# Feed-forward up-projection: moving one more pair of weight units from plain products to the seven-product scheme, with the start of that phase rescheduled

A Trainium2 kernel in raw Bass, reviewed for correctness before it was run.

## The reference

~~~python
import jax
import jax.numpy as jnp
from jax import lax
import numpy as np
D_MODEL = 1024
BATCH = 1
SEQ = 512
DEPTH = 2
HEAD_DIM = 64
N_HEADS_MIX = D_MODEL // HEAD_DIM
H_MOBA = N_HEADS_MIX // 4
H_NSA = N_HEADS_MIX // 2
H_SB = N_HEADS_MIX - H_MOBA - H_NSA
D_MIX = N_HEADS_MIX * HEAD_DIM
ROT_DIM = HEAD_DIM // 4
ROPE_THETA = 500000.0
Q_BLOCK = 128
MOBA_BLOCK = 256
MOBA_TOPK = 3
NSA_KV_HEADS = 2
NSA_GROUP = H_NSA // NSA_KV_HEADS
NSA_CMP_LEN = 32
NSA_CMP_STRIDE = 16
NSA_CMP_HIDDEN = 256
NSA_SLC_BLOCK = 64
NSA_SLC_TOPN = 16
NSA_WINDOW = 512
NSA_FORCE_SCORE = 1e4
MEM_TOKENS = 256
X_HEADS = 4
X_HEAD_DIM = D_MODEL // X_HEADS
D_FF = 2816
CONV_WIDTH = 3
MAX_POS_OFFSET = 4096
EPS = 1e-6
NEG = -1e30
PROJ_SIZES = (H_MOBA * HEAD_DIM,) * 3 + (H_NSA * HEAD_DIM,) + (NSA_KV_HEADS * HEAD_DIM,) * 6 + (3 * H_NSA,) + (H_SB * HEAD_DIM,) * 3
D_PROJ = sum(PROJ_SIZES)
kernel_name = 'hybrid_moba_nsa_stickbreaking_block'
def rms_norm(x, g):
    xf = x.astype(jnp.float32)
    y = xf * lax.rsqrt(jnp.mean(xf * xf, axis=-1, keepdims=True) + EPS)
    return (y * g.astype(jnp.float32)).astype(x.dtype)
def rope_partial(x, pos):
    half = ROT_DIM // 2
    inv_freq = ROPE_THETA ** (-jnp.arange(half, dtype=jnp.float32) / half)
    ang = pos.astype(jnp.float32)[:, None, :, None] * inv_freq
    cos = jnp.cos(ang).astype(x.dtype)
    sin = jnp.sin(ang).astype(x.dtype)
    x1 = x[..., :half]
    x2 = x[..., half:ROT_DIM]
    return jnp.concatenate([x1 * cos - x2 * sin, x2 * cos + x1 * sin, x[..., ROT_DIM:]], axis=-1)
def masked_softmax(s, mask):
    s = jnp.where(mask, s.astype(jnp.float32), NEG)
    return jax.nn.softmax(s, axis=-1) * mask
def heads(t, n):
    B, S, _ = t.shape
    return t.reshape(B, S, n, HEAD_DIM).transpose(0, 2, 1, 3)
def chunks_to_seq(o):
    nq, B, H, Q, D = o.shape
    return o.transpose(1, 2, 0, 3, 4).reshape(B, H, nq * Q, D)
def moba_attention(q, k, v):
    B, H, S, D = q.shape
    L = MOBA_BLOCK
    nb = -(-S // L)
    pad = nb * L - S
    kp = jnp.pad(k, ((0, 0), (0, 0), (0, pad), (0, 0))).reshape(B, H, nb, L, D)
    vp = jnp.pad(v, ((0, 0), (0, 0), (0, pad), (0, 0))).reshape(B, H, nb, L, D)
    k_mean = jnp.mean(kp, axis=3)
    kk = max(1, min(MOBA_TOPK, nb - 1))
    scale = D ** -0.5
    bi = jnp.arange(B)[:, None, None, None]
    hi = jnp.arange(H)[None, :, None, None]
    blk = jnp.arange(nb)
    def chunk(c):
        q0 = c * Q_BLOCK
        qpos = q0 + jnp.arange(Q_BLOCK)
        qc = lax.dynamic_slice_in_dim(q, q0, Q_BLOCK, axis=2)
        own = q0 // L
        gate = jnp.einsum('bhqd,bhnd->bhqn', qc, k_mean).astype(jnp.float32)
        gate = jnp.where(blk < own, gate, NEG)
        _, idx = lax.top_k(gate, kk)
        valid = idx < own
        k_sel = kp[bi, hi, idx]
        v_sel = vp[bi, hi, idx]
        s_sel = jnp.einsum('bhqd,bhqnld->bhqnl', qc, k_sel).reshape(B, H, Q_BLOCK, kk * L)
        m_sel = jnp.broadcast_to(valid[..., None], (B, H, Q_BLOCK, kk, L)).reshape(B, H, Q_BLOCK, kk * L)
        k_own = lax.dynamic_index_in_dim(kp, own, axis=2, keepdims=False)
        v_own = lax.dynamic_index_in_dim(vp, own, axis=2, keepdims=False)
        s_own = jnp.einsum('bhqd,bhld->bhql', qc, k_own)
        kpos = own * L + jnp.arange(L)
        m_own = jnp.broadcast_to(kpos[None, :] <= qpos[:, None], (B, H, Q_BLOCK, L))
        s = jnp.concatenate([s_sel, s_own], axis=-1) * scale
        m = jnp.concatenate([m_sel, m_own], axis=-1)
        p = masked_softmax(s, m).astype(v.dtype)
        p_sel = p[..., :kk * L].reshape(B, H, Q_BLOCK, kk, L)
        p_own = p[..., kk * L:]
        return jnp.einsum('bhqnl,bhqnld->bhqd', p_sel, v_sel) + jnp.einsum('bhql,bhld->bhqd', p_own, v_own)
    return chunks_to_seq(lax.map(chunk, jnp.arange(S // Q_BLOCK)))
def nsa_num_cmp(S):
    return (S - NSA_CMP_LEN) // NSA_CMP_STRIDE + 1
def nsa_compress(x, pe, w1, w2):
    B, G, S, D = x.shape
    nc = nsa_num_cmp(S)
    idx = np.arange(nc)[:, None] * NSA_CMP_STRIDE + np.arange(NSA_CMP_LEN)[None, :]
    blocks = (x[:, :, idx] + pe).reshape(B, G, nc, NSA_CMP_LEN * D)
    return jax.nn.gelu(blocks @ w1) @ w2
def nsa_overlap(S):
    nc = nsa_num_cmp(S)
    nsb = S // NSA_SLC_BLOCK
    cs = np.arange(nc) * NSA_CMP_STRIDE
    ce = cs + NSA_CMP_LEN
    bs = np.arange(nsb) * NSA_SLC_BLOCK
    be = bs + NSA_SLC_BLOCK
    ov = (cs[:, None] < be[None, :]) & (ce[:, None] > bs[None, :])
    return jnp.asarray(ov.astype(np.float32))
def nsa_attention(q, kc, vc, ks, vs, kw, vw, gates):
    B, H, S, D = q.shape
    G, R = NSA_KV_HEADS, NSA_GROUP
    nc = kc.shape[2]
    nsb = S // NSA_SLC_BLOCK
    topn = min(NSA_SLC_TOPN, nsb)
    SL = NSA_SLC_BLOCK
    cmp_end = jnp.asarray(np.arange(nc) * NSA_CMP_STRIDE + NSA_CMP_LEN - 1)
    overlap = nsa_overlap(S)
    ksb = ks.reshape(B, G, nsb, SL, D)
    vsb = vs.reshape(B, G, nsb, SL, D)
    kwp = jnp.pad(kw, ((0, 0), (0, 0), (NSA_WINDOW, 0), (0, 0)))
    vwp = jnp.pad(vw, ((0, 0), (0, 0), (NSA_WINDOW, 0), (0, 0)))
    scale = D ** -0.5
    bi = jnp.arange(B)[:, None, None, None]
    gi = jnp.arange(G)[None, :, None, None]
    jb = jnp.arange(nsb)
    def chunk(c):
        q0 = c * Q_BLOCK
        qpos = q0 + jnp.arange(Q_BLOCK)
        qg = lax.dynamic_slice_in_dim(q, q0, Q_BLOCK, axis=2).reshape(B, G, R, Q_BLOCK, D)
        gc = lax.dynamic_slice_in_dim(gates, q0, Q_BLOCK, axis=2).reshape(B, G, R, Q_BLOCK, 3)
        s_c = jnp.einsum('bgrqd,bgnd->bgrqn', qg, kc) * scale
        p_c = masked_softmax(s_c, cmp_end[None, :] <= qpos[:, None])
        o_c = jnp.einsum('bgrqn,bgnd->bgrqd', p_c.astype(vc.dtype), vc)
        imp = jnp.einsum('bgrqn,nj->bgqj', p_c, overlap)
        cur = (qpos // SL)[:, None]
        forced = (jb == 0) | (jb == cur) | (jb == cur - 1)
        imp = jnp.where(forced, NSA_FORCE_SCORE, imp)
        imp = jnp.where(jb <= cur, imp, NEG)
        _, sidx = lax.top_k(imp, topn)
        k_sel = ksb[bi, gi, sidx]
        v_sel = vsb[bi, gi, sidx]
        kpos = sidx[..., None] * SL + jnp.arange(SL)
        m_s = (kpos <= qpos[:, None, None])[:, :, None].reshape(B, G, 1, Q_BLOCK, topn * SL)
        s_s = jnp.einsum('bgrqd,bgqnld->bgrqnl', qg, k_sel).reshape(B, G, R, Q_BLOCK, topn * SL) * scale
        p_s = masked_softmax(s_s, m_s).reshape(B, G, R, Q_BLOCK, topn, SL)
        o_s = jnp.einsum('bgrqnl,bgqnld->bgrqd', p_s.astype(vs.dtype), v_sel)
        k_win = lax.dynamic_slice_in_dim(kwp, q0, Q_BLOCK + NSA_WINDOW, axis=2)
        v_win = lax.dynamic_slice_in_dim(vwp, q0, Q_BLOCK + NSA_WINDOW, axis=2)
        wpos = q0 - NSA_WINDOW + jnp.arange(Q_BLOCK + NSA_WINDOW)
        dlt = qpos[:, None] - wpos[None, :]
        m_w = (dlt >= 0) & (dlt < NSA_WINDOW) & (wpos >= 0)[None, :]
        s_w = jnp.einsum('bgrqd,bgkd->bgrqk', qg, k_win) * scale
        p_w = masked_softmax(s_w, m_w)
        o_w = jnp.einsum('bgrqk,bgkd->bgrqd', p_w.astype(vw.dtype), v_win)
        o = gc[..., 0:1] * o_c + gc[..., 1:2] * o_s + gc[..., 2:3] * o_w
        return o.reshape(B, H, Q_BLOCK, D)
    return chunks_to_seq(lax.map(chunk, jnp.arange(S // Q_BLOCK)))
def stick_breaking_attention(q, k, v):
    B, H, S, D = q.shape
    scale = D ** -0.5
    kpos = jnp.arange(S)
    def chunk(c):
        q0 = c * Q_BLOCK
        qpos = q0 + jnp.arange(Q_BLOCK)
        qc = lax.dynamic_slice_in_dim(q, q0, Q_BLOCK, axis=2)
        z = jnp.einsum('bhqd,bhkd->bhqk', qc, k).astype(jnp.float32) * scale
        causal = kpos[None, :] < qpos[:, None]
        sp = jnp.where(causal, jax.nn.softplus(z), 0.0)
        tail = lax.cumsum(sp, axis=3, reverse=True) - sp
        a = jnp.where(causal, jnp.exp(jax.nn.log_sigmoid(z) - tail), 0.0)
        return jnp.einsum('bhqk,bhkd->bhqd', a.astype(v.dtype), v)
    return chunks_to_seq(lax.map(chunk, jnp.arange(S // Q_BLOCK)))
def hybrid_mixer(h, pos, w_in, w_out, cmp_pe_k, cmp_pe_v, cmp_wk1, cmp_wk2, cmp_wv1, cmp_wv2):
    B, S, _ = h.shape
    proj = h @ w_in
    cuts = [int(c) for c in np.cumsum(PROJ_SIZES)[:-1]]
    (mq, mk, mv, nq, nkc, nvc, nks, nvs, nkw, nvw, ng, sq, sk, sv) = jnp.split(proj, cuts, axis=-1)
    o_moba = moba_attention(rope_partial(heads(mq, H_MOBA), pos), rope_partial(heads(mk, H_MOBA), pos), heads(mv, H_MOBA))
    nc = nsa_num_cmp(S)
    pos_end = pos[:, np.arange(nc) * NSA_CMP_STRIDE + NSA_CMP_LEN - 1]
    kc = rope_partial(nsa_compress(heads(nkc, NSA_KV_HEADS), cmp_pe_k, cmp_wk1, cmp_wk2), pos_end)
    vc = nsa_compress(heads(nvc, NSA_KV_HEADS), cmp_pe_v, cmp_wv1, cmp_wv2)
    gates = jax.nn.sigmoid(ng).reshape(B, S, H_NSA, 3).transpose(0, 2, 1, 3)
    o_nsa = nsa_attention(rope_partial(heads(nq, H_NSA), pos), kc, vc,
                          rope_partial(heads(nks, NSA_KV_HEADS), pos), heads(nvs, NSA_KV_HEADS),
                          rope_partial(heads(nkw, NSA_KV_HEADS), pos), heads(nvw, NSA_KV_HEADS), gates)
    o_sb = stick_breaking_attention(heads(sq, H_SB), heads(sk, H_SB), heads(sv, H_SB))
    o = jnp.concatenate([o_moba, o_nsa, o_sb], axis=1)
    return o.transpose(0, 2, 1, 3).reshape(B, S, D_MIX) @ w_out
def cross_attention(h, m, wq, wk, wv, wo):
    B, S, _ = h.shape
    M = m.shape[1]
    q = (h @ wq).reshape(B, S, X_HEADS, X_HEAD_DIM)
    k = (m @ wk).reshape(B, M, X_HEADS, X_HEAD_DIM)
    v = (m @ wv).reshape(B, M, X_HEADS, X_HEAD_DIM)
    s = jnp.einsum('bshd,bmhd->bhsm', q, k).astype(jnp.float32) * (X_HEAD_DIM ** -0.5)
    p = jax.nn.softmax(s, axis=-1).astype(v.dtype)
    o = jnp.einsum('bhsm,bmhd->bshd', p, v).reshape(B, S, D_MODEL)
    return o @ wo
def conv_ffn(h, w_up, conv_w, conv_b, w_down):
    u = h @ w_up
    a, b = u[..., :D_FF], u[..., D_FF:]
    a = lax.conv_general_dilated(a, conv_w[:, None, :].astype(a.dtype), window_strides=(1,),
                                 padding=[(CONV_WIDTH - 1, 0)], dimension_numbers=('NWC', 'WIO', 'NWC'),
                                 feature_group_count=D_FF) + conv_b
    return (jax.nn.gelu(a) * b) @ w_down
def setup_inputs(seed: int = 0) -> dict:
    key = jax.random.key(seed)
    ks = jax.random.split(key, 28)
    f32 = jnp.float32
    def w(k, shape, fan_in):
        return jax.random.normal(k, shape, f32) * fan_in ** -0.5
    def gain(k, n=D_MODEL):
        return 1.0 + 0.02 * jax.random.normal(k, (DEPTH, n), f32)
    x = jax.random.normal(ks[0], (BATCH, SEQ, D_MODEL), f32)
    mem = jax.random.normal(ks[1], (BATCH, MEM_TOKENS, D_MODEL), f32)
    offset = jax.random.randint(ks[2], (BATCH, 1), 0, MAX_POS_OFFSET, dtype=jnp.int32)
    positions = offset + jnp.arange(SEQ, dtype=jnp.int32)[None, :]
    cmp_in = NSA_CMP_LEN * HEAD_DIM
    return {
        'x': x,
        'mem': mem,
        'positions': positions,
        'norm_mix_pre': gain(ks[3]),
        'norm_mix_post': gain(ks[4]),
        'w_in': w(ks[5], (DEPTH, D_MODEL, D_PROJ), D_MODEL),
        'w_out': w(ks[6], (DEPTH, D_MIX, D_MODEL), D_MIX),
        'cmp_pe_k': 0.02 * jax.random.normal(ks[7], (DEPTH, NSA_CMP_LEN, HEAD_DIM), f32),
        'cmp_pe_v': 0.02 * jax.random.normal(ks[8], (DEPTH, NSA_CMP_LEN, HEAD_DIM), f32),
        'cmp_wk1': w(ks[9], (DEPTH, cmp_in, NSA_CMP_HIDDEN), cmp_in),
        'cmp_wk2': w(ks[10], (DEPTH, NSA_CMP_HIDDEN, HEAD_DIM), NSA_CMP_HIDDEN),
        'cmp_wv1': w(ks[11], (DEPTH, cmp_in, NSA_CMP_HIDDEN), cmp_in),
        'cmp_wv2': w(ks[12], (DEPTH, NSA_CMP_HIDDEN, HEAD_DIM), NSA_CMP_HIDDEN),
        'norm_x_pre': gain(ks[13]),
        'norm_x_post': gain(ks[14]),
        'norm_mem': gain(ks[15]),
        'x_wq': w(ks[16], (DEPTH, D_MODEL, D_MODEL), D_MODEL),
        'x_wk': w(ks[17], (DEPTH, D_MODEL, D_MODEL), D_MODEL),
        'x_wv': w(ks[18], (DEPTH, D_MODEL, D_MODEL), D_MODEL),
        'x_wo': w(ks[19], (DEPTH, D_MODEL, D_MODEL), D_MODEL),
        'norm_ffn_pre': gain(ks[20]),
        'norm_ffn_post': gain(ks[21]),
        'ffn_w_up': w(ks[22], (DEPTH, D_MODEL, 2 * D_FF), D_MODEL),
        'ffn_conv_w': w(ks[23], (DEPTH, CONV_WIDTH, D_FF), CONV_WIDTH),
        'ffn_conv_b': 0.01 * jax.random.normal(ks[24], (DEPTH, D_FF), f32),
        'ffn_w_down': w(ks[25], (DEPTH, D_FF, D_MODEL), D_FF),
    }
def reference(x, mem, positions, norm_mix_pre, norm_mix_post, w_in, w_out, cmp_pe_k, cmp_pe_v,
              cmp_wk1, cmp_wk2, cmp_wv1, cmp_wv2, norm_x_pre, norm_x_post, norm_mem,
              x_wq, x_wk, x_wv, x_wo, norm_ffn_pre, norm_ffn_post, ffn_w_up, ffn_conv_w, ffn_conv_b, ffn_w_down):
    h = x
    for l in range(DEPTH):
        a = rms_norm(h, norm_mix_pre[l])
        mix = hybrid_mixer(a, positions, w_in[l], w_out[l], cmp_pe_k[l], cmp_pe_v[l],
                           cmp_wk1[l], cmp_wk2[l], cmp_wv1[l], cmp_wv2[l])
        h = h + rms_norm(mix, norm_mix_post[l])
        a = rms_norm(h, norm_x_pre[l])
        m = rms_norm(mem, norm_mem[l])
        h = h + rms_norm(cross_attention(a, m, x_wq[l], x_wk[l], x_wv[l], x_wo[l]), norm_x_post[l])
        a = rms_norm(h, norm_ffn_pre[l])
        h = h + rms_norm(conv_ffn(a, ffn_w_up[l], ffn_conv_w[l], ffn_conv_b[l], ffn_w_down[l]), norm_ffn_post[l])
    return h
_drawn_inputs = setup_inputs
def setup_inputs(seed=0):
    import zlib
    import numpy as np
    out = dict(_drawn_inputs(seed))
    spreads = {}
    factors = {'norm_mix_post': 2.865,
     'cmp_pe_k': 8.0,
     'cmp_pe_v': 5.165,
     'norm_x_pre': 3.428,
     'norm_x_post': 3.253,
     'norm_ffn_pre': 3.031,
     'norm_ffn_post': 4.19,
     'ffn_conv_b': 8.0}
    for name, (base, spread) in spreads.items():
        noise = np.random.default_rng([zlib.crc32(name.encode()), seed]).standard_normal(out[name].shape)
        drawn = base * np.exp(spread * noise) if base else spread * noise
        out[name] = jnp.asarray(drawn.astype(out[name].dtype))
    for name, factor in factors.items():
        out[name] = (out[name] * factor).astype(out[name].dtype)
    return out
~~~

## The kernel before

This version passed the check below.

Parts that the change does not touch are left out, as marked.

~~~python
import numpy as np
import concourse.bass as bass
from concourse import mybir
from contextlib import ExitStack
F32 = mybir.dt.float32
F32R = mybir.dt.float32r
I32 = mybir.dt.int32
ACT = mybir.ActivationFunctionType
ALU = mybir.AluOpType
AX = mybir.AxisListType
P = 128
D = 1024
S = 512
T = S // P
KD = D // P
DEPTH = 2
HD = 64
NPROJ = 2840
FF = 2816
NF = FF // P
MEM = 256
EPS = 1e-6
NEG = -1e30
NCMP = 31
CMPP = 32
MQ, MK, MV = 0, 256, 512
NQ, NKC, NVC, NKS, NVS, NKW, NVW = 768, 1280, 1408, 1536, 1664, 1792, 1920
NG, SQ, SK, SV = 2048, 2072, 2328, 2584
RING = 2
UW = 2048
U_XK, U_OUT, U_XV, U_XQ, U_XO, U_UP, U_DOWN = 16, 20, 24, 28, 32, 36, 58
UNITS = 70
U_SEVEN, SEVENS = 42, 16
PLAIN = 3
HELD = 8
assert UNITS % RING == 0
IN_W = [512] * 5 + [280]
GROUPS = [(0, "moba"), (1, "moba"), (6, "sb"), (2, "sel"), (2, "cmp"), (2, "win"), (3, "sel"), (3, "cmp"), (3, "win"),
          (7, "sb"), (4, "sel"), (4, "cmp"), (4, "win"), (5, "sel"), (5, "cmp"), (5, "win")]
ITEMS = []
for g, (_, kind) in enumerate(GROUPS):
    if kind != "cmp":
        ITEMS += [(g, t) for t in range(T)]
    if kind == "win":
        ITEMS.insert(len(ITEMS) - 2, (g - 1, 0))
NI = len(ITEMS)
KIND = [GROUPS[g][1] for g, _ in ITEMS]
SOFT = [k not in ("cmp", "sb") for k in KIND]
LAST = [max(i for i in range(NI) if ITEMS[i][0] == g) for g in range(len(GROUPS))]
SCORED = [i for i in range(NI) if KIND[i] != "cmp"]
OT_ORDER = [m for m, kind in GROUPS if kind not in ("cmp", "sel")]
LAG_T, LAG_V = 4, 5
STEPS = NI + LAG_V
PROBS = 4
CMP_STEPS = [1, 2]
GATE_STEP = 6
FILL_STEPS = [4, 4, 5, 5, 6, 6, 7, 7, 8, 9, 9, 10, 11, 11, 12, 12, 13, 13, 14, 14,
              29, 30, 30, 31, 32, 32, 33, 33, 34, 34, 35, 35]
HI_STEPS = [-1, 0, 1, 3, 8, 9, 18, 21, 34, 35, 40, 43]
LO_STEPS = [-1, 0, 2, 4, 9, 10, 19, 22, 35, 36, 41, 44]
O_STEPS = {14: 0, 44: 1}
O_LO_STEPS = {24: 0, 46: 1}
BLOCKS = [("q", 0), ("k", 0), ("q", 1), ("k", 1), ("q", 6), ("k", 2), ("q", 2), ("k", 4), ("k", 5), ("q", 3),
          ("q", 7), ("k", 3), ("q", 4), ("q", 5)]
BLOCK_COL = {"q": [MQ, MQ + P, NQ, NQ + P, NQ + 2 * P, NQ + 3 * P, SQ, SQ + P],
             "k": [MK, MK + P, SK, SK + P, NKS, NKW]}
BLOCK_STEPS = 4
EARLY = [1792, 2048, 0, 768]
XLAG_T, XLAG_V = 3, 5
XPROBS = 5
XPIECES = {4 * head + 3 + XLAG_V + 2 * d: 2 * head + d for head in range(4) for d in range(2)}
XSTEPS = max(XPIECES) + 1
XEARLY = 2
XO_STEPS = {17: 1, 19: 2, 21: 0}
# ... lines 75 to 110 left out
ROWS_AT = (0, 16, 24)
# ... lines 112 to 114 left out
def pieces_ahead(inst):
    return 3 if inst else 4
def up_bank(jp, half):
    return 2 * (jp % 2) + 4 * half
PARTS = ("11", "s2", "s1", "12", "s3", "s4")
HI_PARTS = ("11", "s1", "s2", "12", "s4", "s3")
LO_PARTS = ("11", "s1", "12", "s3", "s4")
SUMS = ("s1", "s2", "s3", "s4")
# ... lines 123 to 145 left out
def build(nc, x, mem, positions, norm_mix_pre, norm_mix_post, w_in, w_out, cmp_pe_k, cmp_pe_v,
# ... lines 147 to 150 left out
    with ctx:
# ... lines 152 to 163 left out
        WL = region(RING * UW * 4)
# ... lines 165 to 167 left out
        X = region(2 * KD * S * 4 + CMPP * 4)
# ... lines 169 to 175 left out
        Y = region(T * NPROJ * 4)
# ... lines 177 to 186 left out
        R = region(T * D * 4)
# ... lines 188 to 197 left out
        V = region(1024)
# ... lines 199 to 201 left out
        M = region(2 * D * 4)
        m_lo = view("m_lo", [P, KD, MEM], F32R, M)
        gain_row_ffn = view("gain_row_ffn", [P, D], F32, M)
        W = region(32768 + 32)
# ... lines 206 to 254 left out
        banks = ctx.enter_context(nc.psum_tensor("banks", [P, 8 * 512], F32))
# ... lines 256 to 258 left out
        def signal(name, per_layer, start=0):
            s = Signal(ctx.enter_context(nc.semaphore(name)), per_layer, start)
            signals[name] = s
            return s
        def plain(name):
            return ctx.enter_context(nc.semaphore(name))
# ... lines 265 to 407 left out
        def shape_unit(flat, u):
# ... lines 409 to 411 left out
            if u >= U_DOWN:
                n = len(down_pieces(u - U_DOWN))
                return flat[:, 0:D * n].rearrange("p (k n) -> p k n", k=n)
            two = U_OUT <= u < U_XV or U_XV <= u < U_XQ or U_XO <= u < U_UP
            return flat.rearrange("p (k n) -> p k n", k=2 if two else 8)
        def whole(u, buf, ups):
            return ups[u - U_UP][:] if U_UP <= u < U_UP + 2 else buf[:, u % RING, :]
        def split_unit(u):
            return shape_unit(whole(u, w_hi, up_hi), u), shape_unit(whole(u, w_lo, up_lo), u)
# ... lines 421 to 439 left out
            at = place_of(w, part) % HELD
            return buf[:, at // 4, 512 * (at % 4):512 * (at % 4) + 512].rearrange("p (k n) -> p k n", n=P)
        def wait_spent(eng, l, w, part):
            if part == "22":
                wait_unit(eng, l, U_SEVEN + w)
            else:
                eng.wait_ge(part_spent.sem, part_spent.at(l, 3 + nth(PARTS, w, part)))
        def wait_place(eng, l, w, part):
            old = place_of(w, part) - HELD
            if old < -4:
                wait_unit(eng, l, U_SEVEN - 2)
            elif old < -1:
                eng.wait_ge(part_spent.sem, part_spent.at(l, old + 5))
            elif old == -1:
                wait_unit(eng, l, U_SEVEN - 1)
            else:
                wait_spent(eng, l, *part_at(old))
        def psum_21(w):
            return banks[:, 1024 * (2 * (w % 2) if w else 3):][:, 0:1024].rearrange("p (i n) -> p i n", i=2)[:, :, 256:512]
        def psum_s2(w):
            return banks[:, 1024 * (2 * (w % 2) + 1):][:, 0:1024].rearrange("p (i n) -> p i n", i=2)[:, :, 256:512]
        def by_halves(part):
            return part.rearrange("p (i k) n -> p i k n", i=2)
        def k_of(v):
            return v.rearrange("p i (k n) -> p i k n", n=P)
        def column(w, b):
            return 2 * PLAIN + 2 * (w // 2) + b
        def half_bank(w, name):
            return bank(4 * (w % 2) + ("c11", "c12", "c21", "c22").index(name), 256)
        def column_bank(half, b):
            return halves(banks[:, 2048 * half + 1024 * b:2048 * half + 1024 * b + 1024])[:, :, 0:256]
        def halves(v):
            return v.rearrange("p (i t) -> p i t", i=2)
        def tokens_of(v, i, j):
            return v[:, 4 * i:4 * i + 4, 256 * j:256 * j + 256]
        def place_free(u):
            return u - 1 if 2 <= u < 4 or U_UP + 2 <= u < U_UP + 4 else u + 1
        def load_first_gain(eng, l):
            eng.dma_start(vec_a[0:8, :], norm_mix_pre[l].rearrange("(k p) -> k p", p=P)).then_inc(gain_vec_landed.sem, 16)
# ... lines 479 to 508 left out
        def wait_out(eng, l, post, t):
            if t < 3:
                eng.wait_ge(out_psum.sem, out_psum.at(l, 3 * post + t + 1))
            else:
                wait_unit(eng, l, (U_XV, U_UP, UNITS)[post] - 1)
        def wait_xv(eng, l, b):
            if b < 3:
                eng.wait_ge(xv_psum.sem, xv_psum.at(l, b + 1))
            else:
                wait_unit(eng, l, U_XQ - 1)
        def wait_cols(eng, l, done, n, u, m):
            if m == 0:
                eng.wait_ge(done.sem, done.at(l, n + 1))
            else:
                wait_unit(eng, l, u)
# ... lines 524 to 634 left out
        def _(pool):
# ... lines 636 to 660 left out
            for l in range(DEPTH):
# ... lines 662 to 711 left out
                def part_low(w, part):
                    u = U_SEVEN + w
                    pool.wait_ge(piece_hi.sem, piece_hi.at(l, nth(HI_PARTS, w, part)))
                    hi, lo = part_of(w_hi, w, part), part_of(w_lo, w, part)
                    if part in ("11", "12"):
# ... lines 717 to 785 left out
        def _(act):
            count = [0]
            def link(ins):
                count[0] += 1
                ins.then_inc(act_chain, 1)
                act.wait_ge(act_chain, count[0])
            def rms_estimate(src, junk, c, done):
                link(act.activation(junk, src, ACT.Square, accum_out=sums[:, c:c + 1]))
                link(act.activation(est[:, c:c + 1], sums[:, c:c + 1], ACT.Ln, scale=1.0 / D, bias=eps_t[:]))
# ... lines 795 to 806 left out
            for l in range(DEPTH):
                def cast_halves(n):
                    plain_units = UNITS - SEVENS
                    while next_half[0] < min(2 * plain_units * l + plain_before(n), 2 * plain_units * DEPTH):
# ... lines 811 to 813 left out
                        if (half if at_l == 0 and u == 0 else not half):
                            act.wait_ge(raw_landed[u % RING], landed(at_l, u))
                            if u == U_DOWN:
                                wait_spent(act, at_l, SEVENS - 1, "s1")
                            elif u == U_DOWN + 1:
                                wait_unit(act, at_l, U_DOWN - 1)
# ... lines 820 to 824 left out
                        next_half[0] += 1
                def cast_to(n):
                    cast_halves(2 * n)
                if l == 0:
# ... lines 829 to 932 left out
                act.wait_ge(proj_act.sem, proj_act.at(l, 10))
                def copy_o(m, done, n):
                    act.wait_ge(done.sem, done.at(l, n))
                    inc(act.activation(oT[:, m, :], bank(6), ACT.Copy), oT_done)
                def exponentials(i):
# ... lines 938 to 1064 left out
                hi_pieces(2, range(KD, 2 * KD))
                cast_to(U_UP + 4)
                def g_parts(i):
                    k = down_pieces(i)
                    act.wait_ge(gT_done.sem, gT_done.at(l, k[-1] + 1))
                    if k[0] >= 4:
                        act.wait_ge(unit_used.sem, unit_used.at(l, U_DOWN if k[0] < 12 else U_DOWN + (k[-1] - 8) // 2 + 2))
                    inc(act.activation(down_parts(k[0], len(k))[0], gT[:, k[0]:k[-1] + 1, :], ACT.Copy), g_hi)
                def gelu_of(f):
                    act.wait_ge(conved.sem, conved.at(l, f + 1))
                    if f >= 3:
                        act.wait_ge(gT_done.sem, gT_done.at(l, f - 2))
                    inc(act.activation(gel[:, f % 3, :], conv[:, f % 3, 0:S], ACT.Gelu_apprx_tanh,
                                       bias=vecs[:, 130 + f:131 + f]), gelued)
                def token_high(i):
# ... lines 1080 to 1083 left out
                    if i == 3:
                        wait_unit(act, l, U_SEVEN - 1)
                    inc(act.activation(tok_hi[i][:], tok_sum[i][:], ACT.Copy), tok_hi_made)
                def part_high(w, part):
                    u = U_SEVEN + w
                    if part in ("11", "12", "22"):
                        act.wait_ge(raw_landed[u % RING], landed(l, u))
                        src = quarter(u, part != "11", part == "22")
                    else:
                        act.wait_ge(part_summed.sem, part_summed.at(l, nth(SUMS, w, part)))
                        src = s4_sum[:] if part == "s4" else part_of(w_sum, w, part)
                    wait_place(act, l, w, part)
                    if part == "s2":
                        ins = act.activation(by_halves(part_of(w_hi, w, part)), k_of(psum_s2(w)), ACT.Copy)
                    else:
                        ins = act.activation(part_of(w_hi, w, part), src, ACT.Copy)
                    inc(ins, part_22_hi if part == "22" else piece_hi)
                def keep_first(w):
                    wait_spent(act, l, w, "11")
                    if w >= 2:
                        act.wait_ge(made_21.sem, made_21.at(l, w - 1))
                    inc(act.activation(keep_1[:, w % 2, :], half_bank(w, "c11"), ACT.Copy), kept_1)
                def copy_21(w):
                    u = U_SEVEN + w
                    act.wait_ge(raw_landed[u % RING], landed(l, u))
                    if w == 0:
                        act.wait_ge(gT_done.sem, gT_done.at(l, 4))
                    elif w == 1:
                        act.wait_ge(gT_done.sem, gT_done.at(l, 6))
                    else:
                        done = (conved, gT_done)[w % 2]
                        act.wait_ge(done.sem, done.at(l, column(w - 2, 0) + 1))
                    inc(act.activation(k_of(psum_21(w)), by_halves(quarter(u, 0, 1)), ACT.Copy), copied_21)
                def tap(w, b):
                    f = column(w, b)
                    done = made_21 if b else made_12
                    act.wait_ge(done.sem, done.at(l, w + 1))
                    inc(act.activation(halves(conv[:, f % 3, 0:S]), column_bank(0, b), ACT.Copy, scale=vecs[:, 108 + f:109 + f]), tapped)
                token_high(0)
                gelu_of(0)
                token_high(1)
                gelu_of(1)
                cast_to(U_UP + 5)
                token_high(2)
                gelu_of(2)
                gelu_of(3)
                cast_to(U_UP + 6)
                copy_21(0)
                for part in HI_PARTS[:4]:
                    part_high(0, part)
                gelu_of(4)
                gelu_of(5)
                for part in HI_PARTS[4:]:
                    part_high(0, part)
                token_high(3)
                for w in range(SEVENS):
                    after_value, more = w % 2 == 1, w + 1 < SEVENS
                    if after_value:
                        tap(w - 1, 0)
                    keep_first(w)
                    part_high(w, "22")
                    if more:
                        part_high(w + 1, "11")
                    if after_value:
                        tap(w - 1, 1)
                    elif w:
                        gelu_of(column(w - 1, 1))
                    if more:
                        copy_21(w + 1)
                        for part in ("s1", "s2", "12"):
                            part_high(w + 1, part)
                    if after_value:
                        gelu_of(column(w, 0))
                    if more:
                        part_high(w + 1, "s4")
                        part_high(w + 1, "s3")
                    if w in (8, 10, 12):
                        g_parts((w - 8) // 2)
                gelu_of(NF - 1)
                cast_to(U_DOWN + 1)
                act.preload_act_table_set("natural_log_exp_and_others")
                for i in range(3, 12):
                    g_parts(i)
                    cast_to(U_DOWN + i + 1)
                cast_to(UNITS + 1)
                post_sum(2, 0)
                post_sum(2, 1)
                cast_to(UNITS + 2)
                post_sum(2, 2)
                if l == DEPTH - 1:
                    act.wait_ge(tail_psum, 1)
                    act.activation(rows[:, 3, 0:512], bank(6), ACT.Square, accum_out=sums[:, 34:35]).then_inc(tail_sums, 1)
                    wait_out(act, l, 2, 3)
                    act.activation(rows[:, 3, 512:D], bank(7), ACT.Square, accum_out=sums[:, 35:36]).then_inc(tail_sums, 1)
                    act.wait_ge(tail_sums, 2)
                    act.wait_ge(tail_bias, 1)
# ... lines 1180 to 1184 left out
        def _(dve):
# ... lines 1186 to 1233 left out
            for l in range(DEPTH):
# ... lines 1235 to 1265 left out
                if l == 0:
                    lo, raw_part, hi = (v(0, 0) for v in (lo_half, raw_half, hi_half))
                    dve.wait_ge(pro_cast, 1)
                    dve.tensor_tensor(lo[:, 0], raw_part[:, 0], hi[:, 0].bitcast(F32), ALU.subtract).then_inc(pro_low, 1)
                    dve.wait_ge(vecs_ready.sem, vecs_ready.at(l, 1))
                    lo_pieces(0, range(1))
                    dve.wait_ge(hi_made.sem, hi_made.at(0, 1))
                    dve.tensor_tensor(lo[:, 1], raw_part[:, 1], hi[:, 1].bitcast(F32), ALU.subtract).then_inc(pro_low, 1)
                    lo_pieces(0, range(1, 4))
                    dve.wait_ge(hi_made.sem, hi_made.at(0, 3))
# ... lines 1276 to 1519 left out
                lo_pieces(2, range(KD, 2 * KD))
                def g_rest(i):
                    dve.wait_ge(g_hi.sem, g_hi.at(l, i + 1))
                    k = down_pieces(i)
                    part_hi, part_lo = down_parts(k[0], len(k))
                    inc(dve.tensor_tensor(part_lo, gT[:, k[0]:k[-1] + 1, :], part_hi.bitcast(F32), ALU.subtract), g_lo)
                def gate(f):
                    dve.wait_ge(gelued.sem, gelued.at(l, f + 1))
                    jp, b = divmod(f, 2)
                    if jp < PLAIN:
                        wait_cols(dve, l, up_psum, 2 * jp + 1, U_UP + 2 * jp + 1, b)
                        inc(dve.tensor_tensor(gT[:, f, :], gel[:, f % 3, :], bank(up_bank(jp, 1) + b), ALU.mult), gT_done)
                    else:
                        dve.wait_ge(made_21.sem, made_21.at(l, 2 * (jp - PLAIN) + 1 + b))
                        dve.wait_ge(made_12.sem, made_12.at(l, 2 * (jp - PLAIN) + 2))
                        inc(dve.tensor_tensor(halves(gT[:, f, :]), halves(gel[:, f % 3, :]), column_bank(1, b), ALU.mult), gT_done)
                def conv_taps(f):
                    jp, b = divmod(f, 2)
                    cv = conv[:, f % 3, :]
                    wcol = lambda i: vecs[:, 64 + 22 * i + f:65 + 22 * i + f]
                    if jp < PLAIN:
                        src = bank(up_bank(jp, 0) + b)
                        wait_cols(dve, l, up_psum, 2 * jp, U_UP + 2 * jp, b)
                        if f >= 3:
                            dve.wait_ge(gelued.sem, gelued.at(l, f - 2))
# ... lines 1545 to 1547 left out
                    else:
                        src = column_bank(0, b)
                        dve.wait_ge(tapped.sem, tapped.at(l, f - 2 * PLAIN + 1))
                        second, third = (halves(cv[:, i:i + S]) for i in (1, 2))
                        link(dve.scalar_tensor_tensor(second, src, wcol(1), second, ALU.mult, ALU.add))
                        inc(dve.scalar_tensor_tensor(third, src, wcol(0), third, ALU.mult, ALU.add), conved)
                def token_sum(n):
                    part = lambda v, i, j: tokens_of(v, i, j).bitcast(F32)
                    if n == 0:
# ... lines 1557 to 1562 left out
                    else:
# ... lines 1564 to 1566 left out
                        inc(dve.tensor_tensor(tok_sum[n][:], tok_sum[n][:], part(a_lo, i, j), ALU.add), tok_summed)
                def token_low(i):
                    dve.wait_ge(tok_hi_made.sem, tok_hi_made.at(l, i + 1))
                    inc(dve.tensor_tensor(tok_lo[i][:], tok_sum[i][:], tok_hi[i][:].bitcast(F32), ALU.subtract), tok_lo_made)
                def part_sum(w, part):
                    u = U_SEVEN + w
                    dst = {"s2": psum_s2(w), "s4": s4_sum[:]}[part] if part in ("s2", "s4") else part_of(w_sum, w, part)
                    s1 = part_of(w_sum, w, "s1")
                    if part == "s4":
                        if w:
                            dve.wait_ge(piece_lo.sem, piece_lo.at(l, nth(LO_PARTS, w - 1, "s4")))
                        dve.wait_ge(piece_hi.sem, piece_hi.at(l, nth(HI_PARTS, w, "s2")))
                        ins = dve.tensor_tensor(by_halves(dst), by_halves(quarter(u, 1, 0)), k_of(psum_s2(w)), ALU.subtract)
                    elif part == "s2":
                        dve.wait_ge(part_summed.sem, part_summed.at(l, nth(SUMS, w, "s1")))
                        if w >= 2 and w % 2 == 0:
                            dve.wait_ge(tapped.sem, tapped.at(l, w))
                        ins = dve.tensor_tensor(k_of(dst), by_halves(s1), by_halves(quarter(u, 0, 0)), ALU.subtract)
                    else:
                        wait_place(dve, l, w, part)
                        dve.wait_ge(copied_21.sem, copied_21.at(l, w + 1))
                        other = by_halves(quarter(u, part == "s1", part == "s1"))
                        ins = dve.tensor_tensor(by_halves(dst), other, k_of(psum_21(w)), ALU.add if part == "s1" else ALU.subtract)
                    inc(ins, part_summed)
                def part_s2_low(w):
                    dve.wait_ge(piece_hi.sem, piece_hi.at(l, nth(HI_PARTS, w, "s2")))
                    inc(dve.tensor_tensor(by_halves(part_of(w_lo, w, "s2")), k_of(psum_s2(w)), by_halves(part_of(w_hi, w, "s2").bitcast(F32)), ALU.subtract), part_s2_lo)
                def keep_sixth(w):
                    wait_spent(dve, l, w, "s2")
                    dve.wait_ge(kept_1.sem, kept_1.at(l, w + 1))
                    inc(dve.tensor_tensor(keep_16[:], half_bank(w, "c21"), keep_1[:, w % 2, :], ALU.add), kept_16)
                def keep_fifth(w):
                    wait_spent(dve, l, w, "s1")
                    inc(dve.tensor_tensor(keep_15[:], half_bank(w, "c12"), keep_1[:, w % 2, :], ALU.add), kept_15)
                def make_22(w):
                    wait_spent(dve, l, w, "s3")
                    dve.wait_ge(kept_15.sem, kept_15.at(l, w + 1))
                    inc(dve.tensor_tensor(half_bank(w, "c22"), half_bank(w, "c21"), keep_15[:], ALU.add), made_22)
                def make_12(w):
                    wait_spent(dve, l, w, "s4")
                    dve.wait_ge(kept_16.sem, kept_16.at(l, w + 1))
                    inc(dve.tensor_tensor(half_bank(w, "c12"), half_bank(w, "c12"), keep_16[:], ALU.add), made_12)
                def make_21(w):
                    wait_spent(dve, l, w, "22")
                    inc(dve.tensor_tensor(half_bank(w, "c21"), half_bank(w, "c21"), keep_1[:, w % 2, :], ALU.add), made_21)
                def columns(w, b):
                    (gate if w % 2 else conv_taps)(column(w, b))
                link(dve.memset(conv[:, :, S:S + 2], 0.0))
                token_sum(0)
                conv_taps(0)
                token_sum(1)
                conv_taps(1)
                gate(0)
                gate(1)
                token_sum(3)
                token_low(0)
                conv_taps(2)
                token_low(1)
                conv_taps(3)
                gate(2)
                gate(3)
                conv_taps(4)
                part_sum(0, "s1")
                part_sum(0, "s2")
                conv_taps(5)
                part_sum(0, "s3")
                part_sum(0, "s4")
                part_s2_low(0)
                gate(4)
                gate(5)
                for w in range(SEVENS):
                    if w:
                        make_12(w - 1)
                        columns(w - 1, 0)
                        if w in (10, 12, 14):
                            g_rest((w - 10) // 2)
                        make_21(w - 1)
                    if w == 0:
                        dve.wait_ge(tok_hi_made.sem, tok_hi_made.at(l, 4))
                        inc(dve.tensor_tensor(tok_lo[3], tok_sum[3][:], tok_hi[3].bitcast(F32), ALU.subtract), tok_lo_made)
                    keep_sixth(w)
                    if w + 1 < SEVENS:
                        part_sum(w + 1, "s1")
                    keep_fifth(w)
                    if w + 1 < SEVENS:
                        part_sum(w + 1, "s2")
                        part_sum(w + 1, "s3")
                        part_sum(w + 1, "s4")
                    make_22(w)
                    if w + 1 < SEVENS:
                        part_s2_low(w + 1)
                    if w:
                        columns(w - 1, 1)
                make_12(SEVENS - 1)
# ... lines 1661 to 1663 left out
                for i in range(3, 12):
                    g_rest(i)
                dve.wait_ge(gain_landed[2].sem, gain_landed[2].at(l, 16))
                for t in range(T - 1):
# ... lines 1668 to 1685 left out
        def _(pe):
# ... lines 1687 to 1691 left out
            pe.wait_ge(pro_const, 1)
            def three(dst, st_hi, st_lo, mv_hi, mv_lo, first, last, shared=False):
                pe.matmul(dst, st_lo, mv_hi, start=first, stop=False, skip_group_check=shared)
                pe.matmul(dst, st_hi, mv_lo, start=False, stop=False, skip_group_check=shared)
# ... lines 1696 to 1707 left out
            for l in range(DEPTH):
# ... lines 1709 to 1799 left out
                def head_block(j):
                    kind, row = BLOCKS[j]
                    col = BLOCK_COL[kind][row]
                    if j >= 5:
                        done = blk_act if (j - 3) % 2 == 0 else blk_dve
                        pe.wait_ge(done.sem, done.at(l, (j - 3) // 2 + 1))
                    block_transpose(block_bank(j), lambda t: proj[:, t, col:col + P])
                def proj_evicted(c):
# ... lines 1808 to 1884 left out
                for c in range(1, 6):
                    for kh in range(2):
# ... lines 1887 to 1920 left out
                        for t, half in [(t, half) for half in range(2) for t in range(T)] if first else [(t, half) for t in range(T) for half in range(2)]:
                            if (c, kh, t, half) == (2, 0, 2, 0):
                                pe.wait_ge(vecs_ready.sem, vecs_ready.at(l, 2))
                            if c >= 2 and kh == 0 and half == 0:
                                done = proj_act if t < 2 else proj_dve
                                pe.wait_ge(done.sem, done.at(l, 2 * (c - 2) + t % 2 + 1))
                            if (c, kh, t, half) == (5, 0, 3, 0):
                                pe.wait_ge(cmp_gelu.sem, cmp_gelu.at(l, 1))
# ... lines 1929 to 2075 left out
                for u in range(4):
# ... lines 2077 to 2090 left out
                    if u == 2:
                        pe.wait_ge(rows_done.sem, rows_done.at(l, 4))
                        for k in range(4):
                            transpose_rows(k)
                def cols_gemm(u, b, done, inst=None, ahead=None):
                    hi, lo = unit(u)
                    for m in range(2):
# ... lines 2098 to 2142 left out
                def xvalues(j):
# ... lines 2144 to 2147 left out
                    for m in range(2):
                        cols = slice(P * j, P * j + P)
                        ins = three(bank(5 + j % 3), xv_hi[:, m, cols], xv_lo[:, m, cols], xpT_hi[:, head % 2, m, :], xpT_lo[:, head % 2, m, :],
                                    m == 0, m == 1)
                    inc(ins, xo_psum)
                def xo_unit_0(b):
                    hi, lo = unit(U_XO)
                    rest(U_XO)
                    pe.wait_ge(xexped.sem, xexped.at(l, 16 if b == 0 else 13 + b))
# ... lines 2157 to 2159 left out
                    for k in range(2):
                        three(bank(b), a_hi[:, k, st], a_lo[:, k, st], hi[:, k, nn], lo[:, k, nn], k == 0, False)
                for i in range(XEARLY, XSTEPS):
                    if i < 16:
# ... lines 2164 to 2174 left out
                for half in range(2):
                    tokens = slice(256 * half, 256 * half + 256)
                    for j in range(2):
                        hi, lo = unit(U_UP + j)
                        if j:
                            pe.wait_ge(h_done.sem, h_done.at(l, T + 3))
                        for m in range(2):
                            for k in range(KD):
                                p = KD * half + k
                                if m == 0 and k == 4:
                                    rest(U_UP + j)
                                if j == 0 and m == 0:
                                    pe.wait_ge(aT_lo.sem, aT_lo.at(l, ROWS_AT[2] + p + 1))
                                    if k < KD - 3:
                                        transpose_piece(2, p + 3)
                                if (half, j, m, k) == (0, 1, 1, 6):
                                    up_pieces(1)
                                mm = slice(P * m, P * m + P)
                                ins = three(bank(up_bank(0, j) + m, 256, 256 * half), hi[:, k, mm], lo[:, k, mm],
                                            a_hi[:, k, tokens], a_lo[:, k, tokens], k == 0, k == KD - 1)
                            if half:
                                inc(ins, (up_psum, unit_used)[m])
                cols_gemm(U_UP + 2, up_bank(1, 0), up_psum)
                cols_gemm(U_UP + 3, up_bank(1, 1), up_psum)
                pe.wait_ge(gT_done.sem, gT_done.at(l, 2))
                cols_gemm(U_UP + 4, up_bank(2, 0), up_psum)
                hi, lo = unit(U_SEVEN - 1)
                for k in range(KD):
                    if k == 4:
                        rest(U_SEVEN - 1)
                    for m in range(2):
                        mm = slice(P * m, P * m + P)
                        ins = three(bank(up_bank(2, 1) + m), hi[:, k, mm], lo[:, k, mm], a_hi[:, k, :], a_lo[:, k, :], k == 0, k == KD - 1)
                        if k == KD - 1:
                            inc(ins, (up_psum, unit_used)[m])
                    if k in (1, 3, 5):
                        inc(ins, part_spent)
                def product(w, part, name, mv_hi, mv_lo, first=False):
                    st_hi, st_lo = part_of(w_hi, w, part), part_of(w_lo, w, part)
                    for k in range(4):
                        ins = three(half_bank(w, name), st_hi[:, k, :], st_lo[:, k, :], mv_hi[:, k, :], mv_lo[:, k, :],
                                    first and k == 0, k == 3, True)
                    inc(ins, unit_used if part == "22" else part_spent)
                def product_4(w):
                    pe.wait_ge(part_22_lo.sem, part_22_lo.at(l, w + 1))
                    pe.wait_ge(made_22.sem, made_22.at(l, w + 1))
                    if w == 0:
                        pe.wait_ge(tok_lo_made.sem, tok_lo_made.at(l, 3))
                    product(w, "22", "c21", tok_hi[3], tok_lo[3])
                def wait_banks(w, name):
                    if w < 2:
                        done, n = (conved, gT_done)[w], {"c11": 5, "c12": 6, "c21": 3}[name]
                    else:
                        done, n = (conved, gT_done)[w % 2], column(w - 2, name == "c21") + 1
                    pe.wait_ge(done.sem, done.at(l, n))
                for w in range(SEVENS):
                    wait_banks(w, "c11")
                    pe.wait_ge(piece_lo.sem, piece_lo.at(l, nth(LO_PARTS, w, "11")))
                    pe.wait_ge(part_summed.sem, part_summed.at(l, nth(SUMS, w, "s3")))
                    product(w, "11", "c11", tokens_of(a_hi, 0, 0), tokens_of(a_lo, 0, 0), True)
                    if w:
                        product_4(w - 1)
                    if w == 0:
                        pe.wait_ge(tok_lo_made.sem, tok_lo_made.at(l, 2))
                    pe.wait_ge(part_s2_lo.sem, part_s2_lo.at(l, w + 1))
                    wait_banks(w, "c21")
                    product(w, "s2", "c21", tok_hi[1], tok_lo[1], True)
                    pe.wait_ge(piece_lo.sem, piece_lo.at(l, nth(LO_PARTS, w, "s1")))
                    wait_banks(w, "c12")
                    product(w, "s1", "c12", tok_hi[0], tok_lo[0], True)
                    pe.wait_ge(piece_lo.sem, piece_lo.at(l, nth(LO_PARTS, w, "12")))
                    pe.wait_ge(kept_1.sem, kept_1.at(l, w + 1))
                    product(w, "12", "c11", tokens_of(a_hi, 1, 0), tokens_of(a_lo, 1, 0))
                    pe.wait_ge(piece_lo.sem, piece_lo.at(l, nth(LO_PARTS, w, "s3")))
                    pe.wait_ge(kept_16.sem, kept_16.at(l, w + 1))
                    if w == 0:
                        pe.wait_ge(tok_3_lo_made.sem, tok_3_lo_made.at(l, 1))
                    product(w, "s3", "c21", tok_hi[2], tok_lo[2])
                    pe.wait_ge(piece_lo.sem, piece_lo.at(l, nth(LO_PARTS, w, "s4")))
                    pe.wait_ge(kept_15.sem, kept_15.at(l, w + 1))
                    product(w, "s4", "c12", tokens_of(a_hi, 1, 1), tokens_of(a_lo, 1, 1))
                product_4(SEVENS - 1)
                def down_bank(i, b):
                    if i == 0 and b % 2 == 0:
                        done = gT_done if b >= 4 else conved
                        pe.wait_ge(done.sem, done.at(l, NF if b % 4 else NF - 1))
                rows_gemm(U_DOWN, 12, 2, lambda i: pe.wait_ge(g_lo.sem, g_lo.at(l, i + 1)), down_bank,
                          last_half=(lambda: first_pieces(l + 1)) if l + 1 < DEPTH else None)
# ... lines 2263 to 2265 left out
_INS = ["x", "mem", "positions", "norm_mix_pre", "norm_mix_post", "w_in", "w_out", "cmp_pe_k", "cmp_pe_v",
# ... lines 2267 to 2269 left out
def kernel(**inputs):
# ... lines 2271 to 2274 left out
    for name in _INS:
        a = np.ascontiguousarray(inputs[name])
        arrays["in_" + name] = a
        args.append(nc.dram_tensor("in_" + name, a.shape, mybir.dt.from_np(a.dtype), kind="ExternalInput").ap())
    out = nc.dram_tensor("out_dram", (1, S, D), F32, kind="ExternalOutput").ap()
# ... lines 2280 to 2283 left out
~~~

## The change

The up-projection handles its first column pairs with ordinary three-pass matmuls and the rest with a seven-product (Winograd) scheme on 2x2 blocks. The change cuts the plain pairs from three to two and raises the seven-product units from 16 to 18, so that more columns need 7/8 of the matmul work. The PSUM place of unit 0's copied quarter, the bank waits and the start-up order on ScalarE, VectorE and TensorE are refitted to the shorter plain phase. The early conversion of the first gated chunks moves two units later.

~~~diff
--- before.py
+++ after.py
@@ -29,10 +29,10 @@
 RING = 2
 UW = 2048
 U_XK, U_OUT, U_XV, U_XQ, U_XO, U_UP, U_DOWN = 16, 20, 24, 28, 32, 36, 58
 UNITS = 70
-U_SEVEN, SEVENS = 42, 16
-PLAIN = 3
+U_SEVEN, SEVENS = 40, 18
+PLAIN = 2
 HELD = 8
 assert UNITS % RING == 0
 IN_W = [512] * 5 + [280]
 GROUPS = [(0, "moba"), (1, "moba"), (6, "sb"), (2, "sel"), (2, "cmp"), (2, "win"), (3, "sel"), (3, "cmp"), (3, "win"),
@@ -454,9 +454,9 @@
                 wait_unit(eng, l, U_SEVEN - 1)
             else:
                 wait_spent(eng, l, *part_at(old))
         def psum_21(w):
-            return banks[:, 1024 * (2 * (w % 2) if w else 3):][:, 0:1024].rearrange("p (i n) -> p i n", i=2)[:, :, 256:512]
+            return banks[:, 1024 * (2 * (w % 2) if w else 2):][:, 0:1024].rearrange("p (i n) -> p i n", i=2)[:, :, 256:512]
         def psum_s2(w):
             return banks[:, 1024 * (2 * (w % 2) + 1):][:, 0:1024].rearrange("p (i n) -> p i n", i=2)[:, :, 256:512]
         def by_halves(part):
             return part.rearrange("p (i k) n -> p i k n", i=2)
@@ -1105,12 +1105,10 @@
                     inc(act.activation(keep_1[:, w % 2, :], half_bank(w, "c11"), ACT.Copy), kept_1)
                 def copy_21(w):
                     u = U_SEVEN + w
                     act.wait_ge(raw_landed[u % RING], landed(l, u))
-                    if w == 0:
-                        act.wait_ge(gT_done.sem, gT_done.at(l, 4))
-                    elif w == 1:
-                        act.wait_ge(gT_done.sem, gT_done.at(l, 6))
+                    if w < 2:
+                        act.wait_ge(gT_done.sem, gT_done.at(l, 2))
                     else:
                         done = (conved, gT_done)[w % 2]
                         act.wait_ge(done.sem, done.at(l, column(w - 2, 0) + 1))
                     inc(act.activation(k_of(psum_21(w)), by_halves(quarter(u, 0, 1)), ACT.Copy), copied_21)
@@ -1122,18 +1120,16 @@
                 token_high(0)
                 gelu_of(0)
                 token_high(1)
                 gelu_of(1)
-                cast_to(U_UP + 5)
                 token_high(2)
+                copy_21(0)
+                for part in HI_PARTS[:2]:
+                    part_high(0, part)
                 gelu_of(2)
+                for part in HI_PARTS[2:4]:
+                    part_high(0, part)
                 gelu_of(3)
-                cast_to(U_UP + 6)
-                copy_21(0)
-                for part in HI_PARTS[:4]:
-                    part_high(0, part)
-                gelu_of(4)
-                gelu_of(5)
                 for part in HI_PARTS[4:]:
                     part_high(0, part)
                 token_high(3)
                 for w in range(SEVENS):
@@ -1156,10 +1152,10 @@
                         gelu_of(column(w, 0))
                     if more:
                         part_high(w + 1, "s4")
                         part_high(w + 1, "s3")
-                    if w in (8, 10, 12):
-                        g_parts((w - 8) // 2)
+                    if w in (10, 12, 14):
+                        g_parts((w - 10) // 2)
                 gelu_of(NF - 1)
                 cast_to(U_DOWN + 1)
                 act.preload_act_table_set("natural_log_exp_and_others")
                 for i in range(3, 12):
@@ -1617,30 +1613,26 @@
                 token_sum(1)
                 conv_taps(1)
                 gate(0)
                 gate(1)
-                token_sum(3)
                 token_low(0)
+                token_low(1)
+                part_sum(0, "s1")
                 conv_taps(2)
-                token_low(1)
                 conv_taps(3)
-                gate(2)
-                gate(3)
-                conv_taps(4)
-                part_sum(0, "s1")
                 part_sum(0, "s2")
-                conv_taps(5)
                 part_sum(0, "s3")
                 part_sum(0, "s4")
                 part_s2_low(0)
-                gate(4)
-                gate(5)
+                token_sum(3)
+                gate(2)
+                gate(3)
                 for w in range(SEVENS):
                     if w:
                         make_12(w - 1)
                         columns(w - 1, 0)
-                        if w in (10, 12, 14):
-                            g_rest((w - 10) // 2)
+                        if w in (12, 14, 16):
+                            g_rest((w - 12) // 2)
                         make_21(w - 1)
                     if w == 0:
                         dve.wait_ge(tok_hi_made.sem, tok_hi_made.at(l, 4))
                         inc(dve.tensor_tensor(tok_lo[3], tok_sum[3][:], tok_hi[3].bitcast(F32), ALU.subtract), tok_lo_made)
@@ -2194,18 +2186,15 @@
                                             a_hi[:, k, tokens], a_lo[:, k, tokens], k == 0, k == KD - 1)
                             if half:
                                 inc(ins, (up_psum, unit_used)[m])
                 cols_gemm(U_UP + 2, up_bank(1, 0), up_psum)
-                cols_gemm(U_UP + 3, up_bank(1, 1), up_psum)
-                pe.wait_ge(gT_done.sem, gT_done.at(l, 2))
-                cols_gemm(U_UP + 4, up_bank(2, 0), up_psum)
                 hi, lo = unit(U_SEVEN - 1)
                 for k in range(KD):
                     if k == 4:
                         rest(U_SEVEN - 1)
                     for m in range(2):
                         mm = slice(P * m, P * m + P)
-                        ins = three(bank(up_bank(2, 1) + m), hi[:, k, mm], lo[:, k, mm], a_hi[:, k, :], a_lo[:, k, :], k == 0, k == KD - 1)
+                        ins = three(bank(up_bank(1, 1) + m), hi[:, k, mm], lo[:, k, mm], a_hi[:, k, :], a_lo[:, k, :], k == 0, k == KD - 1)
                         if k == KD - 1:
                             inc(ins, (up_psum, unit_used)[m])
                     if k in (1, 3, 5):
                         inc(ins, part_spent)
@@ -2222,9 +2211,9 @@
                         pe.wait_ge(tok_lo_made.sem, tok_lo_made.at(l, 3))
                     product(w, "22", "c21", tok_hi[3], tok_lo[3])
                 def wait_banks(w, name):
                     if w < 2:
-                        done, n = (conved, gT_done)[w], {"c11": 5, "c12": 6, "c21": 3}[name]
+                        done, n = (conved, gT_done)[w], {"c11": 1, "c12": 2, "c21": 3}[name]
                     else:
                         done, n = (conved, gT_done)[w % 2], column(w - 2, name == "c21") + 1
                     pe.wait_ge(done.sem, done.at(l, n))
                 for w in range(SEVENS):
~~~

## The check

The check is the build for the chip, then a run in the instruction-level simulator with its race detector on. The run must end, and the outputs must be finite and agree with the reference within bounds. The ways it can end:

A. it passes
B. a data race: two accesses to the same memory (SBUF, PSUM or DRAM) that nothing orders, a PSUM bank conflict among them
C. a semaphore race: a wait that different increments can meet, or an increment or clear that is not ordered with a wait and can change what the wait sees
D. deadlock or hang: instructions wait on each other for ever, whether the build finds the cycle, the simulator stops, or the run times out
E. NaN or inf turns up in an output or on the way
F. wrong values: finite, but they differ from the reference by more than the check allows
G. a read of memory that was never written or still holds another tile's data, or an access out of bounds
H. the build refuses the kernel: no space, an operand or instruction that the hardware rules do not allow, or a check of the builder such as low-precision accumulation
I. the chip stops the program with an error

## The review, before the run

**Bank map.** With `PLAIN = 2`, `up_bank` gives pair 0 banks 0,1 and 4,5, and pair 1 banks 2,3 and 6,7. No plain pair reuses a bank, so PE can drop `gT_done.at(l, 2)`. Unit 39 now goes to `up_bank(1, 1)`, which is 6,7. Its k-outer loop increments `up_psum` and `unit_used` once each, plus three `part_spent`.

**psum_21(0), banks 4,5 upper halves.** Their plain readers are gate(0) and gate(1). `copy_21` waits `gT_done.at(l, 2)`, and PE does not return there until unit 1. `psum_21(1)` uses the same bytes. DVE's s1 and s3 sums read them first, and ACT passes `part_high(0, "s3")`, which waits for `part_summed`, before `copy_21(1)`. Safe.

**psum_s2(0), banks 2,3 upper halves.** conv_taps(2) and conv_taps(3) read these banks, and `part_sum(0, "s2")` now follows conv_taps(3) directly on DVE. PE has finished there, because conv_taps(3) waits for unit 38. Formerly gate(3) also gave a semaphore path from that read to the write. Now only DVE program order covers this write-after-read, since the wait on s1 refers to an earlier instruction. In-order streaming reads first, so it should hold. It is still a weak place.

**wait_banks.**
- Unit 0: banks 0, 1 and 2 need conved 1, 2 and 3.
- Unit 1: banks 4, 5 and 6 need gT_done 1, 2 and 3.
- These match `{"c11": 1, "c12": 2, "c21": 3}`.
- Banks 3 and 7 are written by DVE after its own conv_taps(3) and gate(3). `part_sum(1, "s2")` also waits for a DVE sum issued after gate(3).
- PE writes bank 2 only after `part_s2_lo`, and bank 0 only after s3. No PE write meets a psum_21 or psum_s2 reader.

**Weight ring at entry.** Units 38 and 39 sit in slots 0 and 1, the same parity as 40 and 41 before. `wait_place` therefore keeps its meaning: the first four places wait for unit 38, then part_spent 1 to 3, then unit 39.

**Weight ring at exit (least trust).** `wait_spent(act, at_l, SEVENS - 1, "s1")` was fitted to 16 units. `wait_place` is called for "22" as well, so there appear to be seven places per unit. 7*16 = 112 is 0 mod 8, but 7*18 = 126 is 6 mod 8. If places follow `PARTS` then "22", unit 17 starts at 119, which is 7 mod 8. Slot 0 then last holds s2, s1, 12 and s3, and waiting for s1 alone is too early. The cast stands after `gelu_of(NF - 1)`, which waits conved 22. DVE issues conv_taps(21) after `make_22(17)`, whose `wait_spent(dve, l, w, "s3")` covers all four. Slot 1 waits for `U_DOWN - 1`. `place_of` is not shown; an order with s4 in place 3 would break this.

**Start-up deadlock.** ACT runs copy_21(0), 11, s1, gelu 2, s2, 12, gelu 3, s4, s3, token_high(3). DVE runs s1, taps 2 and 3, s2, s3, s4, s2 low, token_sum(3), gates 2 and 3. Each wait points backwards:
- s1 needs copy_21.
- gelu 2 needs tap 2.
- s4 needs high s2.
- token_high(3) needs token_sum(3).
- gate 3 needs gelu 3.

The loop then finds tok_hi_made at 4.

**Counts.**
- `up_psum` reaches 4, and gate(2) waits for 4.
- Unit 39 is already covered by `cast_to(U_UP + 4)`, so dropping the two later casts loses nothing.
- `piece_hi` keeps the `HI_PARTS` order, and `part_summed` keeps the `SUMS` order.
- `tok_lo_made` is 1, 2, 3.
- `column(w, b)` ends at 4 + 16 + 1 = 21.
- In `gate` and `conv_taps` the `tapped`, `made_12` and `made_21` indices carry `PLAIN`.
- Signal sizes per layer are not visible. A literal 6 or 16 would be wrong for layer 1, but neighbouring code uses the constants.

**Gated chunks.** ACT calls g_parts at w = 10, 12, 14 and DVE calls g_rest at 12, 14, 16. That is three each, later than before, with chunks long ready.

**Tail banks.** The last units, 16 and 17, keep their parity, so `down_bank` is unchanged.

**Numerics.** Two more of 22 units use the same scheme with hi/lo splitting. The error should barely move.

Chances: A 0.80, B 0.09, C 0.01, D 0.04, E 0.01, F 0.03, G 0.01, H 0.01, I 0.00.

Forecast: A

## The result

The version failed with a data race.

~~~text
RaceCondition: Single-core race (core 0)
WRITE(banks) without proper synchronization with prior op READ(banks) which is DVE instruction #625, but this WRITE is only synchronized with DVE instructions through #624.
Prior Instruction I-6418 : DVE TensorScalarPtr wait:S[dve_chain]>=99 out=[dt.float32@conv_104_set+2:[[1542, 128], [1, 510]]] in=[dt.float32@banks_set+1536:[[4096, 128], [1, 510]], dt.float32@vecs_128_set+67:[[152, 128], [1, 1]], dt.float32@conv_104_set+2:[[1542, 128], [1, 510]]] op0=AluOpType.mult reverse0=False op1=AluOpType.add reverse1=False apply_transpose=False is_tensor_scalar_addr=False is_scalar_tensor_tensor=True is_tensor_tensor_scan=False negate_second_output=False  update:S[conved]++1
Current Instruction I-6420 : DVE TensorTensor wait:S[part_summed]>=1 out=[dt.float32@banks_set+1280:[[4096, 128], [512, 2], [1, 256]]] in=[dt.float32@w_sum_52_set+1024:[[4096, 128], [1, 512]], dt.float32@raw_49_set:[[4096, 128], [256, 4], [1, 128]]] op=AluOpType.subtract  update:S[part_summed]++1
~~~

## The repair

A later version passed the same check. Against the failing version:

~~~diff
--- before.py
+++ after.py
@@ -1569,18 +1569,20 @@
                     dst = {"s2": psum_s2(w), "s4": s4_sum[:]}[part] if part in ("s2", "s4") else part_of(w_sum, w, part)
                     s1 = part_of(w_sum, w, "s1")
                     if part == "s4":
                         if w:
                             dve.wait_ge(piece_lo.sem, piece_lo.at(l, nth(LO_PARTS, w - 1, "s4")))
                         dve.wait_ge(piece_hi.sem, piece_hi.at(l, nth(HI_PARTS, w, "s2")))
                         ins = dve.tensor_tensor(by_halves(dst), by_halves(quarter(u, 1, 0)), k_of(psum_s2(w)), ALU.subtract)
                     elif part == "s2":
                         dve.wait_ge(part_summed.sem, part_summed.at(l, nth(SUMS, w, "s1")))
+                        if w == 0:
+                            dve.wait_ge(conved.sem, conved.at(l, 4))
                         if w >= 2 and w % 2 == 0:
                             dve.wait_ge(tapped.sem, tapped.at(l, w))
                         ins = dve.tensor_tensor(k_of(dst), by_halves(s1), by_halves(quarter(u, 0, 0)), ALU.subtract)
                     else:
                         wait_place(dve, l, w, part)
                         dve.wait_ge(copied_21.sem, copied_21.at(l, w + 1))
                         other = by_halves(quarter(u, part == "s1", part == "s1"))
                         ins = dve.tensor_tensor(by_halves(dst), other, k_of(psum_21(w)), ALU.add if part == "s1" else ALU.subtract)
                     inc(ins, part_summed)
~~~

## Why

**The two instructions.** The prior operation reads `vecs_128_set+67`. In `conv_taps`, `wcol(i)` is column `64 + 22 * i + f`, and 67 is 64 + 22·0 + 3. The instruction is therefore the last tap of `conv_taps(3)`, whose update is `S[conved]++1`. With `jp, b = 1, 1`, its source is `bank(up_bank(1, 0) + 1)`, which is bank 3. It reads elements 1536 to 2045.

The current operation writes `banks_set+1280` as `[512, 2], [1, 256]`, which is elements 1280 to 1535 and 1792 to 2047. `psum_s2(0)` starts at 1024 and takes the upper 256 of each bank, so it gives exactly these addresses. The instruction is `part_sum(0, "s2")`. The two overlap in elements 1792 to 2045, in the upper half of bank 3.

**What ordered them.** The new DVE order is s1, `conv_taps(2)`, `conv_taps(3)`, s2. The only wait on s2 is `part_summed` at 1, which s1 raises, and s1 now stands before both taps. The last tap of `conv_taps(3)` waited for `dve_chain` at 99, so DVE has seen its earlier chained work finish. That fits "synchronized with DVE instructions through #624". The tap itself is #625. It raises `conved`, and nothing on DVE has waited for that value before s2.

**Why the earlier version passed.** There the order was `conv_taps(3)`, `gate(2)`, `gate(3)`, `conv_taps(4)`, s1, `part_sum(0, "s2")`.
- `gate(3)` waits for `gelued` at 4.
- ScalarE's `gelu_of(3)` waits for `conved` at 4 before it raises that value.
- So a semaphore path ran from the tap through ScalarE back to DVE, ahead of s2.
- The wait for s1 also referred to an instruction later than the tap.

The change moved s1 above the taps and both gates below s2, so both covers went. A third went on ScalarE: s1 waits for `copied_21`, and `copy_21(0)`, which used to follow `gelu_of(3)`, now precedes `gelu_of(2)`. Whether putting back just one of those moves would satisfy the detector is not run.

**The repair.** `if w == 0:` with `dve.wait_ge(conved.sem, conved.at(l, 4))` makes s2 wait for the fourth `conved` increment of the layer, which is the tap named in the message. It also covers the third, from `conv_taps(2)`, which reads bank 2. It cannot deadlock on the sum it guards, because `conv_taps(3)` stands earlier in the same DVE stream and needs only earlier work. Both added lines belong to the cure. It is a real wait on the reader's completion, so it orders the access and does more than quiet the check.

The wait is needed only at `w == 0`. `psum_s2(1)` lies in banks 6 and 7. Its s1 sum is issued after `gate(3)`, so the wait on that sum refers to a later instruction than the read. Later units with an even number also wait for `tapped`.

**What has nothing to do with it.** `up_bank(1, 0)` and `psum_s2(0)` are the same before and after. The new `PLAIN` and `SEVENS`, the moved `psum_21(0)`, the `wait_banks` numbers, the dropped casts and the later `g_parts` are unchanged in the repaired version, which passed.

**Not settled.** The message shows only the first conflict. Whether the detector would also have reported the same place in layer 1 is not shown.

## On a chip

Nothing shown measures this case: the Trainium skill's page "VectorE: DVE Perf Modes" reports stale data for an unwaited same-engine read after a write, whereas this is a write after a read. Judging by the code alone, the sum would have to overtake a tap that began streaming bank 3 earlier, and its own writes pass through 256 elements of bank 2 first, so harm looks unlikely; only the detector is known to object.

## The review in hindsight

The review found the exact pair and the lost path, then let it pass, though it called it "still a weak place": "Now only DVE program order covers this write-after-read, since the wait on s1 refers to an earlier instruction. In-order streaming reads first, so it should hold." It assumed that issue order on one engine counts as ordering for a check whose race detector follows semaphores. It gave B 0.09 and placed its least trust in the weight ring's exit, which passed unchanged in the repaired version.

The code showed the convention before any run. Of the printed taps, the `wcol(1)` one goes through `link`; DVE's own definition is left out, but ScalarE's version increments a chain semaphore and waits for it at once. `part_sum` for s2 waits on `part_summed` although s1 runs on the same engine. These waits guard reads after writes, so they do not prove the rule for the opposite hazard, but they show that the kernel does not leave these same-engine dependences to DVE order. The next step was to ask which wait before s2 implied `conved` 4. There is none: s1 precedes both taps, `gate(3)`, which waits for `gelu_of(3)`, now follows s2, and the `copied_21` that s1 waits for is now raised before `gelu_of(3)`. Having written that the semaphore path was gone, the review had the evidence for B.

Its closures of the bank map, start-up deadlock and counts agree with the later passing run, which differs only by the added wait.

## What to carry to other kernels

When instructions of one engine are reordered, list for each moved instruction which earlier completions its waits used to imply, and check that some wait still implies them. A path through another engine can be the only thing that orders two instructions of the same engine, and moving its last link below the write removes it silently. Do not count program order on the Vector engine as completion: here a write after a read on the same bank was refused with the two instructions in the right order.
